# A change to a kernel

A Trainium2 kernel in raw Bass. Each change is traced through the code before it is run; then its result is given, and at the end why.

## The inputs

From the reference program:

~~~python
D_MODEL = 2048
BATCH = 1
SEQ = 256
DEPTH = 1
DEC_BATCH = 1
DEC_SEQ = 32
PAST_LEN = 128
CHUNK = 64
HEAD_DIM = 64
H_A = 12
KV_A = 4
H_IDX = 8
D_IDX = 64
TOPK_MAX = 256
H_B = 10
KV_B = 2
WINDOW = 128
B_PREV = WINDOW // CHUNK
H_C = 10
C_PREV = 8
C_REACH = C_PREV * CHUNK
C_MAX_REL = 256
D_MIX = (H_A + H_B + H_C) * HEAD_DIM
D_FF = 5504
N_BUCKETS = 32
T5_MAX_DIST = 1024
EPS = 1e-6
NEG = -1e30
ATTN_SCALE = HEAD_DIM ** -0.5
IDX_SCALE = (H_IDX * D_IDX) ** -0.5
SPLIT_WIDTHS = (H_A * HEAD_DIM, KV_A * HEAD_DIM, KV_A * HEAD_DIM, H_IDX * D_IDX, D_IDX, H_IDX,
                H_B * HEAD_DIM, KV_B * HEAD_DIM, KV_B * HEAD_DIM,
                H_C * HEAD_DIM, H_C * HEAD_DIM, H_C * HEAD_DIM)
D_IN = sum(SPLIT_WIDTHS)
kernel_name = 'hybrid_streaming_encoder_step'
_drawn_inputs = setup_inputs
def setup_inputs(seed: int = 0) -> dict:
    key = jax.random.key(seed)
    ks = jax.random.split(key, 20)
    nrm = lambda k, shape, s: jax.random.normal(k, shape, jnp.float32) * s
    n_b = min(WINDOW, PAST_LEN)
    n_c = min(C_REACH, PAST_LEN)
    return {
        'x_prompt': nrm(ks[0], (BATCH, SEQ, D_MODEL), 1.0),
        'x_sample': nrm(ks[1], (DEC_BATCH, DEC_SEQ, D_MODEL), 1.0),
        'cache_a_k': nrm(ks[2], (DEPTH, DEC_BATCH, PAST_LEN, KV_A, HEAD_DIM), 1.0),
        'cache_a_v': nrm(ks[3], (DEPTH, DEC_BATCH, PAST_LEN, KV_A, HEAD_DIM), 1.0),
        'cache_a_kidx': nrm(ks[4], (DEPTH, DEC_BATCH, PAST_LEN, D_IDX), 1.0),
        'cache_b_k': nrm(ks[5], (DEPTH, DEC_BATCH, n_b, KV_B, HEAD_DIM), 1.0),
        'cache_b_v': nrm(ks[6], (DEPTH, DEC_BATCH, n_b, KV_B, HEAD_DIM), 1.0),
        'cache_c_k': nrm(ks[7], (DEPTH, DEC_BATCH, n_c, H_C, HEAD_DIM), 1.0),
        'cache_c_v': nrm(ks[8], (DEPTH, DEC_BATCH, n_c, H_C, HEAD_DIM), 1.0),
        'w_in': nrm(ks[9], (DEPTH, D_MODEL, D_IN), D_MODEL ** -0.5),
        'w_out': nrm(ks[10], (DEPTH, D_MIX, D_MODEL), D_MIX ** -0.5),
        'qk_norm': 1.0 + nrm(ks[11], (DEPTH, 6, HEAD_DIM), 0.01),
        'sinks': nrm(ks[12], (DEPTH, H_B), 0.5),
        'c_rel_bias': nrm(ks[13], (DEPTH, 2 * C_MAX_REL + 1, H_C), 0.1),
        't5_rel_bias': nrm(ks[14], (N_BUCKETS, H_A + H_B), 0.1),
        'norm_gains': 1.0 + nrm(ks[15], (DEPTH, 3, D_MODEL), 0.01),
        'w_ffn_gate': nrm(ks[16], (DEPTH, 2, D_MODEL, D_FF), D_MODEL ** -0.5),
        'w_ffn_up': nrm(ks[17], (DEPTH, 2, D_MODEL, D_FF), D_MODEL ** -0.5),
        'w_ffn_down': nrm(ks[18], (DEPTH, 2, D_FF, D_MODEL), D_FF ** -0.5),
    }
def setup_inputs(seed=0):
    import zlib
    import numpy as np
    out = dict(_drawn_inputs(seed))
    spreads = {}
    factors = {'qk_norm': 5.254, 'sinks': 8.0, 'c_rel_bias': 7.729, 't5_rel_bias': 4.903}
    for name, (base, spread) in spreads.items():
        noise = np.random.default_rng([zlib.crc32(name.encode()), seed]).standard_normal(out[name].shape)
        drawn = base * np.exp(spread * noise) if base else spread * noise
        out[name] = __import__('jax').numpy.asarray(drawn.astype(out[name].dtype))
    for name, factor in factors.items():
        out[name] = (out[name] * factor).astype(out[name].dtype)
    return out
~~~

## The kernel

This version passes the check below. Parts that the changes do not touch are left out, as marked.

~~~python
from contextlib import ExitStack
import numpy as np
import concourse.bass as bass
from concourse import mybir
ALU = mybir.AluOpType
ACT = mybir.ActivationFunctionType
AX_X = mybir.AxisListType.X
F32 = mybir.dt.float32
F32R = mybir.dt.float32r
P = 128
HD = 64
CHUNK = 64
H_A, KV_A, H_IDX, H_B, KV_B, H_C = 12, 4, 8, 10, 2, 10
T5_BUCKETS, T5_MAX_DIST, C_MAX_REL = 32, 1024, 256
EPS = 1e-6
NEG = -1e30
TAKEN = -3e38
ATTN_SCALE = HD ** -0.5
IDX_SCALE = (H_IDX * HD) ** -0.5
VEC = 3 * P
def t5_onehot():
    nb = T5_BUCKETS // 2
    exact = nb // 2
    rel = 127 - np.arange(VEC)
    n = np.abs(rel)
    nf = np.maximum(n, exact).astype(np.float32)
    large = exact + (np.log(nf / np.float32(exact)) / np.float32(np.log(T5_MAX_DIST / exact))
                     * np.float32(nb - exact)).astype(np.int32)
    bucket = np.where(rel > 0, nb, 0) + np.where(n < exact, n, np.minimum(large, nb - 1))
    return (np.arange(T5_BUCKETS)[:, None] == bucket[None, :]).astype(np.float32)
def in_columns():
    widths = (H_A, KV_A, KV_A, H_IDX, 1, H_IDX / HD, H_B, KV_B, KV_B, H_C, H_C, H_C)
    starts = [0]
    for w in widths:
        starts.append(starts[-1] + int(w * HD))
    qa, ka, va, qi, ki, wi, qb, kb, vb, qc, kc, vc, end = starts
    def whole(start):
        return np.arange(start, start + P)
    def heads(a, b):
        return np.concatenate([np.arange(a, a + HD), np.arange(b, b + HD)])
    strips = [whole(qi + i * P) for i in range(4)] + [whole(ki)] + [whole(ka + i * P) for i in range(4)] + [whole(kb), whole(vb)]
    for i in range(5):
        strips += [whole(kc + i * P), whole(qc + i * P), heads(qb + i * HD, qb + (5 + i) * HD), whole(vc + i * P)]
    for i in range(3):
        strips += [heads(qa + (s * 6 + i) * HD, qa + (s * 6 + 3 + i) * HD) for s in range(2)]
    return np.concatenate(strips)
def out_rows():
    pairs = [(6 * g + i, 6 * g + 3 + i) for g in range(2) for i in range(3)]
    pairs += [(H_A + i, H_A + 5 + i) for i in range(5)]
    pairs += [(H_A + H_B + 2 * i, H_A + H_B + 2 * i + 1) for i in range(5)]
    return np.concatenate([np.arange(h * HD, (h + 1) * HD) for pair in pairs for h in pair])
def in_strips(w):
    k, n = w.shape
    return w.reshape(k // P, P, n // P, P).transpose(2, 1, 0, 3).reshape(n, k // P, P)
class Phase:
    def __init__(self, name, strips, tiles, n0, ld0, **more):
        self.name, self.strips, self.tiles, self.n0, self.ld0 = name, strips, tiles, n0, ld0
        self.more = more
def plan_phases(d_tiles, f_tiles):
    phases, n, ld = [], 0, 0
    thirds = [f_tiles - 2 * (f_tiles // 3), f_tiles // 3, f_tiles // 3]
    def add(name, strips, tiles, **more):
        nonlocal n, ld
        phases.append(Phase(name, strips, tiles, n, 0 if name == "wo" else ld, **more))
        n += strips
        ld += 0 if name == "wo" else strips
    for ffn in range(2):
        f0 = 0
        for t, size in enumerate(thirds):
            add("up", 2 * size, d_tiles, ffn=ffn, f0=f0, size=size, first=t == 0)
            add("down", d_tiles, size, ffn=ffn, f0=f0, size=size, last=t == 2)
            f0 += size
        if ffn == 0:
            add("prep", 11, d_tiles)
            add("cb", 20, d_tiles)
            add("a", 6, d_tiles)
            add("wo", d_tiles, 16)
    for a, b in zip(phases, phases[1:]):
        a.next = b
    phases[-1].next = None
    return phases
def encoder_step(nc, x, cak, cav, caki, cbk, cbv, cck, ccv, w_in, w_out, qk_norm, sinks, c_bias, t5_bias,
                 w_gate, w_up, w_down, onehot,
                 yt, pak, pav, paki, pbk, pbv, pck, pcv, sak, sav, saki, sbk, sbv, sck, scv):
    T_P, T_S = pav.shape[2], sav.shape[2]
    D = w_out.shape[0]
    PAST = cav.shape[2]
    D_FF = w_gate.shape[1]
    NT = T_P + T_S
    DT, FT = D // P, D_FF // P
    assert T_P == 2 * P and T_S == 32 and PAST == P and w_out.shape[1:] == (16, P)
    assert cbv.shape[2] == P and ccv.shape[2] == P
    C_ROW = c_bias.shape[1]
    K_P, K_S = T_P // 4, (PAST + T_S) // 4
    phases = plan_phases(DT, FT)
    thirds = [p.more["size"] for p in phases if p.name == "up"][:3]
    ctx = ExitStack()
    with ctx:
        def sb(name, shape, dt=F32, scope=ctx):
            return scope.enter_context(nc.sbuf_tensor(name, shape, dt))
        def sem(name):
            return ctx.enter_context(nc.semaphore(name))
        x_room = sb("gains_and_x", [P, 3 * DT + DT * NT])
        g_cols = x_room[:, 0:3 * DT]
        xT = x_room[:, 3 * DT:3 * DT + DT * NT].rearrange("p (k n) -> p k n", n=NT)
        def right_sides(name, tiles, scope=ctx, tail=0):
            room = sb(name, [P, 2 * tiles * TILE + tail], F32R, scope)
            spread = room[:, PAD:PAD + 2 * tiles * TILE].rearrange("p (t a b) -> p t a b", a=NT // BLOCK, b=APART)[:, :, :, 0:BLOCK]
            return spread[:, 0:tiles], spread[:, tiles:2 * tiles], room
        def blocks(row):
            return row.rearrange("p (a b) -> p a b", b=BLOCK)
        BLOCK, APART, TILE, PAD = 72, 80, 320, 24
        h_hi, h_lo, _ = right_sides("h_hi_and_lo", DT, tail=64)
        raw = [sb(f"raw{s}", [P, 16, P]) for s in range(2)]
        w_hi = [sb(f"w_hi{s}", [P, 16, P], F32R) for s in range(2)]
        w_lo = [sb(f"w_lo{s}", [P, 16, P], F32R) for s in range(2)]
        with ExitStack() as scope:
            below_second = sb("below_second", [P, 2, NT], F32, scope)
            raw_second = [sb(f"raw_second{s}", [P, 16, P], F32, scope) for s in range(2)]
        with ExitStack() as ffn_scope:
            gu_hi, gu_lo, gu_room = right_sides("gu_hi_and_lo", thirds[0], ffn_scope, tail=PAD)
        o_hi, o_lo, o_room = right_sides("o_hi_and_lo", 16, tail=PAD)
        ident = sb("ident", [P, P])
        mean_d = sb("mean_d", [P, P])
        mean_hd = sb("mean_hd", [P, P])
        mean_hd2 = sb("mean_hd2", [P, 2])
        eps = sb("eps", [P, 1])
        qk_cols = sb("qk_cols", [P, 6])
        sink_rows = sb("sink_rows", [P, 2, 5])
        neg_sinks = sb("neg_sinks", [P, 2, 5])
        rstd = sb("rstd", [P, NT])
        table_first = sb("table_first", [P, 3])
        warm = gu_room[:, 0:512]
        KEYS = T_P + PAST + T_S
        kt_a = sb("kt_a", [P, 2, KEYS])
        kt_b = sb("kt_b", [P, KEYS])
        kt_i = sb("kt_i", [P, KEYS])
        kc_cache = sb("kc_cache", [P, 5, P])
        v_a = sb("v_a", [P, 4, 2 * P])
        v_b = sb("v_b", [P, 4, P])
        WIDE = T_P + P
        z_v_wide = sb("z_v", [P, WIDE])
        q_wide = [sb(f"q_n{s}", [P, WIDE]) for s in range(2)]
        with ExitStack() as scope:
            x_sq = sb("x_sq", [P, DT, NT], F32, scope)
        with ExitStack() as scope:
            g_act = sb("g_act", [P, NT], F32, scope)
            g_sig = sb("g_sig", [P, NT], F32, scope)
            u_act = sb("u_act", [P, NT], F32, scope)
            gu = sb("gu", [P, NT], F32, scope)
            y_t = [sb(f"y_t{s}", [P, NT], F32, scope) for s in range(2)]
        z_prep = sb("z_prep", [P, 10, NT])
        z_q = [sb(f"z_q{s}", [P, NT]) for s in range(2)]
        z_k = sb("z_k", [P, NT])
        z_v = z_v_wide[:, 0:NT]
        zw = z_v[HD:HD + H_IDX, :]
        q_n = [q[:, 0:NT] for q in q_wide]
        sq = sb("sq", [P, NT])
        sq_room = z_prep[:, 4:8, :].rearrange("p k n -> p (k n)")
        sq_wide = [sq_room[:, at:at + WIDE] for at in (0, NT, NT + WIDE)]
        sq_set = [t[:, 0:NT] for t in sq_wide]
        key_hi, key_lo = (o_room[:, t * TILE + PAD:t * TILE + PAD + NT] for t in (5, 16 + 5))
        sqx = sq
        sd_x = z_k
        sd = sb("sd", [P, NT + 12])
        rinv = sb("rinv", [P, NT])
        v_c = sb("v_c", [P, 4, P])
        kt_c = sb("kt_c", [P, KEYS])
        sumsq = kt_c[:, 0:NT]
        with ExitStack() as scope:
            t5_rows = sb("t5_rows", [T5_BUCKETS, H_A + H_B], F32, scope)
            hot = sb("hot", [T5_BUCKETS, VEC], F32, scope)
        s_buf = [sb(f"s_buf{s}", [P, 2, T_P]) for s in range(2)]
        s_buf += [z_prep[:, 0:2, 0:T_P], z_prep[:, 2:4, 0:T_P]]
        p_t = [sb(f"p_t{r}", [P, 4, P]) for r in range(3)]
        vec_t5 = p_t[1][0:H_A + H_B, 0:VEC // P, :].rearrange("p k n -> p (k n)")
        first_rows = p_t[0][:, 0:3, :].rearrange("p k n -> p (k n)")
        bias_rev = [sb(f"bias_rev{s}", [P, 2, T_P]) for s in range(2)]
        idx_acc = [first_rows[:, 0:2 * P], first_rows[:, 2 * P:3 * P], sb("idx_acc2", [P, PAST + T_S])]
        a_mask = [sb(f"a_mask{r}", [P, n]) for r, n in enumerate((2 * P, P, PAST + T_S))]
        nmax = [sb(f"nmax{s}", [P, 2]) for s in range(2)]
        snk = [sb(f"snk{s}", [P, 2]) for s in range(2)]
        esnk = [sb(f"esnk{s}", [P, 2]) for s in range(2)]
        esum = [sb(f"esum{s}", [P, 2]) for s in range(2)]
        einv = [sb(f"einv{s}", [P, 2]) for s in range(2)]
        q_scale = sb("q_scale", [P, 12])
        w_tok = sb("w_tok", [P, 3, H_IDX])
        top8 = sb("top8", [P, 8])
        psum = [ctx.enter_context(nc.psum_tensor(f"bank{b}", [P, 512], F32)) for b in range(8)]
        bank_w = psum[0:2]
        bank_s = psum[2:4]
        bank_t = psum[4:6]
        bank_o = psum[6]
        bank_m = psum[7]
        vec_dram = nc.dram_tensor("bias_vectors", (H_A + H_B, VEC), F32, kind="Internal").ap()
        ld = [sem("strip_loaded0"), sem("strip_loaded1")]
        ld_wo = [sem("wo_strip_loaded0"), sem("wo_strip_loaded1")]
        ld_half = [sem("wo_half_strip_loaded0"), sem("wo_half_strip_loaded1")]
        hi_rdy = sem("w_hi_ready")
        lo_rdy = sem("w_lo_ready")
        used = sem("strip_multiplied")
        evac = sem("product_read")
        part_used = sem("wo_strip_half_multiplied")
        x_in = [sem(f"x_piece_loaded{c}") for c in range(5)]
        t5_in = sem("t5_table_and_places_loaded")
        small_in = sem("small_inputs_loaded")
        cache_in = sem("key_caches_loaded")
        vcache_in = sem("v_cache_loaded")
        pool_built = sem("pool_constants_cleared")
        consts = sem("constants_built")
        pads_rdy = sem("unused_rows_and_columns_cleared")
        t5_done = sem("t5_vectors_multiplied")
        t5_rdy = sem("t5_vectors_copied")
        vec_out = sem("bias_vectors_stored")
        first_in = [sem(f"first_pair_piece_loaded{i}") for i in range(9)]
        first_hi = sem("first_pair_piece_hi_ready")
        first_lo = sem("first_pair_piece_lo_ready")
        second_hi = sem("second_pair_first_quarter_hi_ready")
        second_lo = sem("second_pair_first_quarter_lo_ready")
        second_in = [sem("second_pair_strip_loaded0"), sem("second_pair_strip_loaded1")]
        warm_rdy = sem("warm_tile_set")
        x_sq_rdy = sem("first_x_squares_ready")
        sqx_rdy = sem("x_squares_ready")
        acc_rdy = sem("x_squares_summed")
        hhi_rdy = sem("h_hi_ready")
        hlo_rdy = sem("h_lo_ready")
        rstd_rdy = sem("x_rstd_ready")
        sig_rdy = sem("silu_ready")
        gu_rdy = sem("gated_ready")
        guh_rdy = sem("gated_hi_ready")
        gul_rdy = sem("gated_lo_ready")
        m_done = sem("misc_bank_written")
        m_free = sem("misc_bank_read")
        sq_rdy = sem("squares_ready")
        rinv_rdy = sem("inverse_norm_ready")
        qk_rdy = sem("key_tile_normalized")
        set_sq = sem("set_squares_ready")
        key_sq = sem("key_squares_and_upper_part_ready")
        kinv_rdy = sem("key_inverse_norm_ready")
        scale_rdy = sem("query_scales_ready")
        qn_rdy = sem("queries_placed")
        qk_done = sem("scores_done")
        s_add = sem("scores_biased")
        mx_raw = sem("sink_max_step")
        sum_sunk = sem("sink_added")
        mx_rdy = sem("neg_max_ready")
        e_rdy = sem("exponentials_ready")
        r_rdy = sem("inverse_sums_ready")
        p_rdy = sem("probabilities_ready")
        t_done = sem("probabilities_transposed")
        c_done = sem("transposed_copied")
        pv_done = sem("unit_output_done")
        ohi_rdy = sem("output_hi_ready")
        olo_rdy = sem("output_lo_ready")
        bias_ld = [sem("bias_loaded0"), sem("bias_loaded1")]
        bias_rdy = sem("bias_ready")
        window_msk = sem("bias_window_masked")
        kc_rdy = sem("c_key_cache_placed")
        vc_ld = sem("c_value_cache_loaded")
        v_out = sem("v_rows_stored")
        k_out = sem("keys_stored")
        misc_out = sem("cache_tails_stored")
        iq_done = sem("index_products_done")
        irelu = sem("index_relu_done")
        iacc = sem("index_scores_summed")
        mask_rdy = sem("selection_ready")
        y_out = [sem("y_stored0"), sem("y_stored1")]
        y_half = sem("last_y_first_rows_ready")
        pe_passed = sem("narrow_product_begins")
        pool_passed = sem("pool_passed_wait")
        dve_link = sem("vector_step")
        block = ctx.enter_context(nc.Block())
        FIRST = [(0, slice(0, 2)), (0, slice(2, 4)), (1, slice(0, 4)), (0, slice(4, 8)), (1, slice(4, 8)),
                 (0, slice(8, 12)), (0, slice(12, 16)), (1, slice(8, 12)), (1, slice(12, 16))]
        def x_piece(i):
            return [at for at, (s, _) in enumerate(FIRST) if s == 0].index(i)
        def first_no(i):
            return sum(k.stop < DT for _, k in FIRST[:i + 1])
        def early_bank(n):
            return psum[2 + n] if isinstance(n, int) and n < 4 else None
        TOK = [slice(P, 2 * P), slice(0, P), slice(T_P, NT)]
        FULL = [slice(P, 2 * P), slice(0, P), slice(T_P, WIDE)]
        ROWS = [P, P, T_S]
        NKEY = [T_P, P, PAST + T_S]
        KEY0 = [0, 0, T_P]
        CONSTS = 2
        PADS = 7
        IN_STRIP = {"prep": 0, "cb": 11, "a": 31}
        def strip_no(ph, j, s):
            return j * 2 + (ph.n0 + s)
        def buf(ph, s):
            return (ph.n0 + s) % 2
        def raw_tile(ph, j, s):
            n = strip_no(ph, j, s)
            return raw_second[s] if isinstance(n, int) and n in (2, 3) else raw[buf(ph, s)]
        def strip_landed(eng, ph, j, s):
            n = strip_no(ph, j, s)
            if isinstance(n, int) and n in (2, 3):
                eng.wait_ge(second_in[s], 32)
                return
            eng.wait_ge(ld[buf(ph, s)], j * 32 + ((ph.ld0 + s) // 2 * 32 - 32))
        def half_tiles(ph, half):
            return (slice(0, 8), slice(8, ph.tiles))[half ^ (ph.name == "wo")]
        def following(ph, j, s):
            if ph.name == "prep" and j * 2 + s == ph.strips - 1:
                return ph.next, 0, 0
            if s == 0:
                return ph, j, 1
            if isinstance(j, int) and j == ph.strips // 2 - 1 and ph.name != "prep":
                return (ph.next, 0, 0) if ph.next else None
            return ph, j + 1, 0
        def bodies(eng, ph, body, peel_first=False, strips=2):
            count = ph.strips // strips
            start = int(peel_first)
            for j in range(start):
                body(j)
            with eng.Fori(start, count - 1) as i:
                body(i)
            body(count - 1)
        idx_units = [(r, t) for r in range(3) for t in range(4)]
        PREP_ITEMS = {
            5: [("w",), ("i", 0), ("i", 1)],
            6: [("i", 2), ("i", 3)],
            7: [("n", "ka0"), ("i", 4), ("t", 0, 0, 1)],
            8: [("n", "ka1"), ("k", "ki"), ("i", 5), ("i", 6)],
            9: [("v", "va0"), ("k", "ka0"), ("i", 7), ("i", 8), ("t", 0, 1, 4)],
            10: [("v", "va1"), ("k", "ka1"), ("i", 9), ("i", 10), ("t", 0, 4, 7)],
            11: [("n", "kb"), ("v", "vb"), ("i", 11)],
            12: [("k", "kb"), ("t", 0, 7, 8), ("t", 1, 0, 3)],
            13: [("t", 1, 3, 8)],
            14: [("s",), ("t", 2, 0, 2)],
        }
        misc_no, norm_no, kout_no, vout_no = {}, {}, {}, {}
        at = 1 + 1
        for step in range(5, 15):
            for it in PREP_ITEMS[step]:
                if it[0] in "nvws":
                    misc_no[it] = at
                    at += 1
                if it[0] == "n":
                    norm_no[it] = len(norm_no)
                if it[0] == "k":
                    kout_no[it] = len(kout_no)
                if it[0] == "v":
                    vout_no[it] = len(vout_no)
        PREP_MISC = range(1 + 1, at)
        def misc_bank(m):
            return bank_o if isinstance(m, int) and m in PREP_MISC and m % 2 == 0 else bank_m
        KEY_NORMS = len(norm_no)
        MISC_CB, MISC_CB0 = 2, at
        MISC_A0 = MISC_CB0 + 4 * MISC_CB
        MISC_A1 = MISC_A0 + 2
        MISC_END = MISC_A1 + 2 * 2 + 1
        VOUT_PREP, KOUT_PREP = len(vout_no), len(kout_no)
        def norm_source(name):
            kt, z, g = {"ka0": (kt_a[:, 0, :], z_prep[:, 0, :], 1), "ka1": (kt_a[:, 1, :], z_prep[:, 1, :], 1),
                        "kb": (kt_b[:, :], z_prep[:, 8, :], 3), "kc": (kt_c[:, :], z_k[:, :], 5)}[name]
            return z, g, [(kt[:, 0:T_P], slice(0, T_P), slice(0, P)), (kt[:, T_P + PAST:KEYS], slice(T_P, NT), slice(0, P))]
        def scale_no(kind, b, p):
            return b + 1 if kind == "cb" else b * 2 + (p - 4)
        PAIR_TILE = {"c": 11, "b": 6}
        phase = {p.name: p for p in phases if p.name not in ("up", "down")}
        def set_squares(b, which):
            return b * 3 + (which + 1)
        def cb_splits(ph, i):
            ahead = [(ph, i * 2 + 1, 0), (ph, i * 2 + 1, 1)]
            return ahead + [(ph, i * 2 + 2, s) if not isinstance(i, int) or i < 4 else (ph.next, 0, s) for s in range(2)]
        RUN0 = 4 * 6
        def run_scored(v):
            return (2 * v, 2 * v + 1) if 0 <= v < 12 else ()
        def run_outputs(v):
            group, part = divmod(v - 2, 3)
            return [group * 6 + u for u in ((0, 1), (2,), (3, 4, 5))[part]] if v >= 2 else []
        def run_sums(v):
            if v < 2 or v % 3 == 1 or v > 9:
                return None
            p = 1 if v % 3 == 0 else 0
            body = 4 + v // 3 if p else 5 + v // 3
            return MISC_A0 + 1 + (body - 5) * 2 + p, body, p
        def run_tile(body, p):
            return (PAIR_TILE["b"] if p else PAIR_TILE["c"]) + 4 if body == 4 else body - 5 + 3 * p
        def run_strip(x):
            return (phase["a"], x // 2, x % 2) if x < 6 else (phase["wo"], (x - 6) // 2, x % 2)
        def s_slot(U, u):
            return (U + u) % 4 if isinstance(U, int) and U >= RUN0 else u % 2
        def wo_bank(j, s):
            return (bank_m, bank_s[1])[s] if isinstance(j, int) and j == 1 else None
        def split_no(ph, j, s, half):
            if ph.name == "wo" and isinstance(j, int) and j == 1:
                return strip_no(ph, 1, 0) * 2 + (1 + s + 2 * half)
            return strip_no(ph, j, s) * 2 + (half + 1)
        def a_squares(b, p):
            return b * 2 + (5 + p + 1)
        def copied_by_act(k):
            return k % 2 == 1
        def scale_col(p, r):
            return 4 * p + 2 * r if r < 2 else 8 + 2 * p
        @block.sync
        def _(sp):
            def pieces(ph, j, s):
                half = [slice(0, 8), slice(8, ph.tiles)]
                m = ph.more
                if ph.name == "up":
                    w, row = (w_gate if s == 0 else w_up)[m["ffn"]], j * P + m["f0"] * P
                elif ph.name == "down":
                    w, row = w_down[m["ffn"]][:, m["f0"]:m["f0"] + m["size"], :], j * 2 * P + s * P
                elif ph.name == "wo":
                    w, row = w_out, j * 2 * P + s * P
                else:
                    w, row = w_in, j * 2 * P + (IN_STRIP[ph.name] + s) * P
                return [(raw_tile(ph, j, s)[:, k, :], w[bass.ds(row, P), k, :]) for k in half]
            def load(ph, j, s, what=None, landed=None):
                n = strip_no(ph, j, s)
                if isinstance(n, int) and n in (4, 5):
                    sp.wait_ge(lo_rdy, (n - 3) * 2)
                elif not (isinstance(n, int) and n < 4):
                    sp.wait_ge(lo_rdy, n * 2 - 2)
                for dst, src in what or pieces(ph, j, s):
                    sp.dma_start(dst, src).then_inc(landed or ld[buf(ph, s)], 16)
# ... lines 420 to 466 left out
        def wo_landed(j):
            if isinstance(j, int) and j < 2:
                return 32 * (j + 1)
            return j * 32 + 16
        @block.tensor
        def _(pe):
            def products(ph, j, s, rhs, ks, n, first_k, last_k, when=None, bank=None):
                for k in ks:
                    if when:
                        when(k)
                    hi, lo = (t[:, ::-1, ::-1] for t in rhs(k))
                    b = buf(ph, s)
                    out = blocks((bank or bank_w[b])[:, 0:NT])[:, ::-1, ::-1]
                    pe.matmul(out, w_hi[b][:, k, :], hi, start=(k == first_k), stop=False)
                    pe.matmul(out, w_lo[b][:, k, :], hi, start=False, stop=False)
                    mm = pe.matmul(out, w_hi[b][:, k, :], lo, start=False, stop=(k == last_k))
                return mm
# ... lines 484 to 503 left out
            def h_rhs(k):
                return h_hi[:, k, :, :], h_lo[:, k, :, :]
            def gu_rhs(k):
                return gu_hi[:, k, :, :], gu_lo[:, k, :, :]
            def o_rhs(k):
                return o_hi[:, k, :, :], o_lo[:, k, :, :]
            def misc_begin(m):
                if isinstance(m, int) and m in PREP_MISC:
                    pe.wait_ge(m_free, m - 1)
                elif not (isinstance(m, int) and m == 0):
                    pe.wait_ge(m_free, m)
            def x_norm(index):
                pe.wait_ge(acc_rdy, DT * (index + 1))
                misc_begin([0, 1, MISC_END][index])
                pe.matmul(bank_m[:, 0:NT], mean_d[:, :], sumsq[:, :], start=True, stop=True).then_inc(m_done, 1)
            def head_sum(m, q):
                pe.wait_ge(sq_rdy, q + 1)
                misc_begin(m)
                pe.matmul(misc_bank(m)[:, 0:NT], mean_hd[:, :], sq[:, :], start=True, stop=True).then_inc(m_done, 1)
            def set_sums(m, squares_done, keys, pairs):
                pe.wait_ge(set_sq, squares_done)
                misc_begin(m)
                if keys:
                    pe.matmul(misc_bank(m)[:, 0:NT], mean_hd[:, :].bitcast(F32R), key_hi, start=True, stop=False)
                    pe.matmul(misc_bank(m)[:, 0:NT], mean_hd[:, :].bitcast(F32R), key_lo, start=False, stop=True)
                for p in pairs:
                    for r in range(3):
                        c = NT + scale_col(p, r)
                        mm = pe.matmul(misc_bank(m)[:, c:c + 2], sq_wide[1 + p][:, FULL[r]], mean_hd2[:, :], start=True, stop=True)
                mm.then_inc(m_done, 1)
            def turn_rows(m, tile, width=T_S):
                misc_begin(m)
                for t in range(2):
                    pe.transpose(misc_bank(m)[:, t * P:(t + 1) * P], tile[:, t * P:(t + 1) * P], ident[:, :])
                pe.transpose(misc_bank(m)[0:width, 2 * P:3 * P], tile[:, T_P:T_P + width], ident[:, :]).then_inc(m_done, 1)
            def settled():
                pe.sem_inc(pe_passed, 1)
            def scores(U, r, b, q, kt, paired):
                if not (paired and b == 1) and not (isinstance(U, int) and U < 1):
                    pe.wait_ge(s_add, U)
                if r == 2:
                    settled()
                for c in range(2):
                    half = slice(c * HD, (c + 1) * HD)
                    mm = pe.matmul(bank_s[c][:, b * T_P:b * T_P + NKEY[r]], q[half, FULL[r]],
                                   kt[half, KEY0[r]:KEY0[r] + NKEY[r]], start=True, stop=True)
                mm.then_inc(qk_done, 1)
# ... lines 551 to 587 left out
                def sc(u):
                    p, r = divmod(u, 3)
                    if r == 0:
                        pe.wait_ge(qn_rdy, body * 2 + (p + 1))
                        if p == 0:
                            pe.wait_ge(qk_rdy, body + (KEY_NORMS + 1))
                    if u == 2:
                        pe.wait_ge(kc_rdy, body + 1)
                    scores(U + u, r, u % 2, q_wide[p], kt[p], True)
                def tp(u):
                    turn_p(U + u, u % 3, u % 2, u % 2)
                def pv(u):
                    p, r = divmod(u, 3)
                    if u == 0:
                        pe.wait_ge(m_free, turn + 1)
                        pe.wait_ge(vc_ld, body * 16 + 16)
                    out_v(U + u, r, pr + p, v[p])
# ... lines 605 to 641 left out
                    def when(k):
                        if k == order[8]:
                            pe.wait_ge(lo_rdy, split_no(ph, j, s, 1))
# ... lines 645 to 672 left out
                def sc(g):
                    body, u = 4 + g // 6, g % 6
                    p, r = divmod(u, 3)
                    if r == 0:
                        pe.wait_ge(qn_rdy, body * 2 + (p + 1))
                    if g == 0:
                        pe.wait_ge(qk_rdy, body + (KEY_NORMS + 1))
                    if g == 2:
                        pe.wait_ge(kc_rdy, body + 1)
                    kt = (kt_c, kt_b)[p] if body == 4 else kt_a[:, p, :]
                    scores(RUN0 + g, r, g % 2, q_wide[p], kt, True)
                def tp(g):
                    turn_p(RUN0 + g, g % 3, g % 2, s_slot(RUN0, g))
                def pv(g):
                    body, u = 4 + g // 6, g % 6
                    p, r = divmod(u, 3)
                    if g == 0:
                        pe.wait_ge(m_free, MISC_A0 + 1)
                        pe.wait_ge(vc_ld, body * 16 + 16)
                    out_v(RUN0 + g, r, body * 2 + p, (v_c, v_b)[p] if body == 4 else v_a[:, :, p * P:(p + 1) * P])
# ... lines 693 to 718 left out
            def prep_items(step):
                for it in PREP_ITEMS.get(step, []):
# ... lines 721 to 728 left out
                    elif it[0] == "w":
                        misc_begin(misc_no[it])
                        pe.wait_ge(evac, phase["prep"].n0 + 5)
                        for t, (a, b) in enumerate(((0, P), (P, 2 * P), (2 * P, NT))):
                            mm = pe.transpose(misc_bank(misc_no[it])[0:b - a, t * H_IDX:(t + 1) * H_IDX], zw[:, a:b], ident[HD:HD + H_IDX, HD:HD + H_IDX])
                        mm.then_inc(m_done, 1)
                    elif it[0] == "i":
# ... lines 736 to 746 left out
            def keep_warm(count):
                for _ in range(count):
                    pe.matmul(bank_m[:, :], warm[:, 0:P], warm, start=True, stop=True)
            def t5_vectors():
                pe.wait_ge(t5_in, 32)
                pe.matmul(bank_o[0:H_A + H_B, 0:VEC], t5_rows[:, :], hot[:, :], start=True, stop=True).then_inc(t5_done, 1)
# ... lines 753 to 760 left out
                    def when(k, s=s):
                        if s == 0:
                            pe.wait_ge(hlo_rdy, k + 1)
# ... lines 764 to 770 left out
            def h_when(index):
                def when(k):
                    pe.wait_ge(hlo_rdy, DT * index + k + 1)
                return when
# ... lines 775 to 794 left out
                    def gu_when(k, g=gated, last=last):
                        if k == 0:
                            pe.wait_ge(gul_rdy, g + last)
                        if k == last:
                            pe.wait_ge(gul_rdy, g + last + 1)
# ... lines 800 to 815 left out
                    def cb_body(i, ph=ph):
                        m = i * MISC_CB + (MISC_CB0 - MISC_CB)
                        pe.wait_ge(evac, i * 4 + ph.n0)
                        attention(i - 1, m, lambda j: strip(ph, i * 2 + j // 2, j % 2, h_rhs),
                                  (m + 1, set_squares(i, 2), True, (0, 1)))
# ... lines 821 to 824 left out
        def v_place(name):
            if name == "vb":
                cols = slice(0, P)
                flat = lambda t: t[0, 0].rearrange("t h d -> t (h d)")
                return v_b, cols, flat(pbv), flat(sbv)[P - T_S:P], 1
            t = int(name[2])
            cols = slice(t * P, (t + 1) * P)
            flat = lambda x: x[0, 0].rearrange("t h d -> t (h d)")[:, cols]
            return v_a, cols, flat(pav), flat(sav), 0
        def k_place(name):
            if name == "ki":
                return kt_i[0:HD, :], paki, saki, 0
            if name == "kb":
                return kt_b, pbk, sbk[:, P - T_S:P], P
            t = int(name[2])
            rows = slice(t * P, (t + 1) * P)
            return kt_a[:, t, :], pak[rows, :], sak[rows, :], 0
        @block.scalar
        def _(act):
# ... lines 844 to 872 left out
            def h_tile(index, j):
                H = j + DT * index
                act.wait_ge(acc_rdy, H)
                act.activation(sqx[:, :], xT[:, j, :], ACT.Square).then_inc(sqx_rdy, 1)
                h_upper(index, j)
            def h_upper(index, j):
                act.activation(h_hi[:, j, :, :], blocks(xT[:, j, :]), ACT.Copy, scale=g_cols[:, bass.ds(j + index * DT, 1)]).then_inc(hhi_rdy, 1)
            def x_norm(index):
                m = [0, 1, MISC_END][index]
                act.wait_ge(m_done, m + 1)
                if index:
                    act.wait_ge(rstd_rdy, index)
                act.activation(sd_x[:, :], bank_m[:, 0:NT], ACT.Sqrt, bias=eps[:, :]).then_inc(m_free, 1)
            def squares(z, n_done):
                act.wait_ge(evac, n_done)
                act.activation(sq[:, :], z, ACT.Square).then_inc(sq_rdy, 1)
            def deviation(m, q):
                act.wait_ge(m_done, m + 1)
                if not (isinstance(q, int) and q == 0):
                    act.wait_ge(rinv_rdy, q)
                act.activation(sd[:, 0:NT], misc_bank(m)[:, 0:NT], ACT.Sqrt, bias=eps[:, :]).then_inc(m_free, 1)
# ... lines 894 to 908 left out
            def place_v(m, v, cols):
                act.wait_ge(m_done, m + 1)
                act.activation(v[:, 0:2, cols], misc_bank(m)[:, 0:2 * P].rearrange("p (t c) -> p t c", t=2), ACT.Copy)
                act.activation(v[0:T_S, 3, cols], misc_bank(m)[0:T_S, 2 * P:3 * P], ACT.Copy).then_inc(m_free, 1)
            def exps(U, u, sink, sign=1.0):
                b, r = u % 2, u % 3
                m, n, slot = ROWS[r], NKEY[r], s_slot(U, u)
                act.wait_ge(mx_rdy, U + u + 1)
                for c in range(2):
                    a = act.activation(s_buf[slot][0:m, c, 0:n], s_buf[slot][0:m, c, 0:n], ACT.Exp, bias=nmax[b][0:m, c:c + 1], scale=sign,
                                       accum_out=esum[b][0:m, c:c + 1])
                if sink:
                    a = act.activation(esnk[b][0:m, :], snk[b][0:m, :], ACT.Exp)
                a.then_inc(e_rdy, 1)
# ... lines 923 to 935 left out
            def out_hi(U, p, tile):
                act.wait_ge(pv_done, U + (3 * p + 3))
                act.activation(o_hi[:, tile, :, :], blocks(bank_o[:, 0:NT]), ACT.Copy).then_inc(ohi_rdy, 1)
            def prep_items(step):
                for it in PREP_ITEMS.get(step, []):
# ... lines 941 to 949 left out
                    elif it[0] == "w":
                        act.wait_ge(m_done, misc_no[it] + 1)
                        act.activation(w_tok[:, 0:2, :], misc_bank(misc_no[it])[:, 0:2 * H_IDX].rearrange("p (t c) -> p t c", t=2), ACT.Copy)
                        act.activation(w_tok[0:T_S, 2, :], misc_bank(misc_no[it])[0:T_S, 2 * H_IDX:3 * H_IDX], ACT.Copy).then_inc(m_free, 1)
                    elif it[0] == "i":
                        u = it[1]
# ... lines 956 to 963 left out
            def attention_pairs(body, turn, splits, tiles, sums):
                U = body * 6
# ... lines 966 to 1025 left out
            def x_squares(half):
                k = slice(8 * half, 8 * half + 8)
                act.activation(x_sq[:, k, :], xT[:, k, :], ACT.Square).then_inc(x_sq_rdy, 1)
# ... lines 1029 to 1033 left out
            for ph in phases:
                if ph.name == "up":
                    F0 = sum(p.more["size"] for p in phases[:phases.index(ph)] if p.name == "up")
                    def body(j, ph=ph, F0=F0):
                        F = j + F0
# ... lines 1039 to 1067 left out
                    def store_y(k, s):
                        act.wait_ge(evac, k + (ph.n0 + 1))
                        act.dma_start(yt[bass.ds(k * P, P), :], y_t[s][:, :]).then_inc(y_out[s], 16)
# ... lines 1071 to 1096 left out
                    def body(j, ph=ph):
                        split(following(ph, j, 0))
                        if isinstance(j, int) and j == 0:
                            x_norm(1)
                        split(following(ph, j, 1))
# ... lines 1102 to 1109 left out
                    def body(i, ph=ph):
                        m = i * MISC_CB + (MISC_CB0 - MISC_CB)
                        attention_pairs(i - 1, m, cb_splits(ph, i), (i + (PAIR_TILE["c"] - 1), i + (PAIR_TILE["b"] - 1)),
                                        (m + 1, i, True, (0, 1)))
# ... lines 1114 to 1123 left out
        def _(dve):
            steps = [0]
            def link(ins):
                steps[0] += 1
                ins.then_inc(dve_link, 1)
                dve.wait_ge(dve_link, steps[0])
# ... lines 1130 to 1145 left out
            def h_tile(index, j):
                H = j + DT * index
                dve.wait_ge(sqx_rdy, H + (1 - DT))
                dve.wait_ge(acc_rdy, H)
                dve.tensor_tensor(sumsq[:, :], sumsq[:, :], sqx[:, :], ALU.add).then_inc(acc_rdy, 1)
                dve.wait_ge(hhi_rdy, H + 1)
                dve.scalar_tensor_tensor(h_lo[:, j, :, :], blocks(xT[:, j, :]), g_cols[:, bass.ds(j + index * DT, 1)],
                                         h_hi[:, j, :, :].bitcast(F32), ALU.mult, ALU.subtract).then_inc(hlo_rdy, 1)
            def x_norm(index, n):
                m = [0, 1, MISC_END][index]
                dve.wait_ge(m_free, m + 1)
                if n:
                    dve.wait_ge(evac, n)
                dve.reciprocal(rstd[:, :], sd_x[:, :]).then_inc(rstd_rdy, 1)
                dve.wait_ge(rstd_rdy, index + 1)
            def read(n, b, dst, rows=slice(0, P), cols=slice(0, NT)):
                dve.wait_ge(used, n + 1)
                return dve.tensor_tensor(dst, (early_bank(n) or bank_w[b])[rows, cols], rstd[rows, cols], ALU.mult)
            def finish(name, m, q):
                z, gain, places = norm_source(name)
                dve.wait_ge(m_free, m + 1)
                if not (isinstance(q, int) and q == 0):
                    dve.wait_ge(qk_rdy, q)
                dve.reciprocal(rinv[:, :], sd[:, 0:NT]).then_inc(rinv_rdy, 1)
                dve.wait_ge(rinv_rdy, q + 1)
                for dst, cols, rows in places:
                    ins = dve.scalar_tensor_tensor(dst, z[rows, cols], qk_cols[rows, gain:gain + 1], rinv[rows, cols], ALU.mult, ALU.mult)
                ins.then_inc(qk_rdy, 1)
# ... lines 1174 to 1189 left out
            def smax(kind, body, u):
                U = body * 6
# ... lines 1192 to 1247 left out
            def out_lo(body, p, tile):
                dve.wait_ge(ohi_rdy, body * 2 + (p + 1))
                dve.tensor_tensor(o_lo[:, tile, :, :], blocks(bank_o[:, 0:NT]), o_hi[:, tile, :, :].bitcast(F32), ALU.subtract).then_inc(olo_rdy, 1)
# ... lines 1251 to 1268 left out
                def unit(g):
                    return ("cb" if g < 6 else "a"), 4 + g // 6, g % 6
                def part(x, half):
                    split(run_strip(x), (half,))
                def scales(m, p, body):
                    set_inverses(m, body, False, (p,))
                def whole(j, t):
                    dve.wait_ge(qn_rdy, j * 2 + (9 + t))
                    read(phase["a"].n0 + j * 2 + t, buf(phase["a"], t), z_q[t][:, :]).then_inc(evac, 1)
# ... lines 1278 to 1308 left out
            def prep_items(step):
                for it in PREP_ITEMS.get(step, []):
# ... lines 1311 to 1314 left out
                    elif it[0] == "i":
# ... lines 1316 to 1321 left out
                        for c in range(2):
                            w = w_tok[0:m, [1, 0, 2][r], 2 * t + c:2 * t + c + 1]
                            acc = idx_acc[r][0:m, :]
                            if t == 0 and c == 0:
# ... lines 1326 to 1352 left out
            def first_piece(i):
                s, k = FIRST[i]
                def lower(t):
                    dve.wait_ge(hhi_rdy, t + 1)
                    dve.scalar_tensor_tensor(h_lo[:, t, :, :], blocks(xT[:, t, :]), g_cols[:, t:t + 1], h_hi[:, t, :, :].bitcast(F32),
                                             ALU.mult, ALU.subtract).then_inc(hlo_rdy, 1)
                if s == 0:
# ... lines 1360 to 1372 left out
            def x_sums():
                dve.wait_ge(x_sq_rdy, 2)
                for n in (8, 4, 2):
                    link(dve.tensor_tensor(x_sq[:, 0:n, :], x_sq[:, 0:n, :], x_sq[:, n:2 * n, :], ALU.add))
                dve.tensor_tensor(sumsq[:, :], x_sq[:, 0, :], x_sq[:, 1, :], ALU.add).then_inc(acc_rdy, DT)
            def place_others():
                dve.wait_ge(t5_done, 1)
                dve.tensor_copy(vec_t5[:, :], bank_o[0:H_A + H_B, 0:VEC]).then_inc(t5_rdy, 1)
                dve.wait_ge(small_in, 16 * 3)
                link(dve.tensor_scalar(neg_sinks[:, :, :].rearrange("p a b -> p (a b)"), sink_rows[:, :, :].rearrange("p a b -> p (a b)"),
                                       -1.0, None, ALU.mult))
            for i in range(len(FIRST)):
                first_piece(i)
            for ph in phases:
                if ph.name == "up":
                    F0 = sum(p.more["size"] for p in phases[:phases.index(ph)] if p.name == "up")
                    def body(j, ph=ph, F0=F0):
                        F = j + F0
# ... lines 1391 to 1474 left out
                elif ph.name == "prep":
                    def body(j, ph=ph):
                        n = strip_no(ph, j, 0)
                        split(following(ph, j, 0))
                        if isinstance(j, int) and j == 0:
                            x_norm(1, ph.n0)
                        read(n, buf(ph, 0), z_prep[:, 4 + j * 2, :]).then_inc(evac, 1)
                        split(following(ph, j, 1))
                        read(n + 1, buf(ph, 1), z_prep[:, 4 + j * 2 + 1, :]).then_inc(evac, 1)
# ... lines 1484 to 1487 left out
                    b = buf(ph, 0)
                    read(n, b, zw, rows=slice(HD, HD + H_IDX))
                    for copy in range(2):
                        for cols, first in ((slice(0, T_P), 0), (slice(T_P, NT), T_P + PAST)):
# ... lines 1492 to 1511 left out
                        def whole(t):
                            if t == 0:
                                dve.wait_ge(qk_rdy, i + KEY_NORMS)
                            elif t < 3:
                                dve.wait_ge(qn_rdy, i * 2 + (t - 2))
                            else:
                                dve.wait_ge(m_done, m + 1)
                            read(n + t, buf(ph, t % 2), zs[t][:, :]).then_inc(evac, 1)
# ... lines 1520 to 1539 left out
            def settled():
                pool.sem_inc(pool_passed, 1)
# ... lines 1542 to 1551 left out
            def windows(first, step, count, apart):
                return bass.AP(vec_dram.tensor, first * VEC, [[step * VEC, count], [1, P], [apart * VEC, 2], [1, T_P]])
# ... lines 1554 to 1571 left out
            def place_c_cache(i):
                pool.tensor_copy(kt_c[:, T_P:T_P + PAST], kc_cache[:, i, :]).then_inc(kc_rdy, 1)
                pool.wait_ge(kc_rdy, i + 1)
                settled()
                pool.dma_start(v_c[:, 2, :], ccv_t[:, bass.ds(i * P, P)]).then_inc(vc_ld, 16)
            ccv_t = ccv[0, 0].rearrange("t h d -> t (h d)")
            def place_q(b, p, n_done, number, gain):
                z = z_q[p]
                square(z, 1 + p, n_done, number)
                if not (isinstance(b, int) and b == 0):
                    pool.wait_ge(qk_done, b * 6 + (3 * p - 3))
                    settled()
                pool.tensor_scalar(q_n[p][:, :], z[:, :], qk_cols[:, gain:gain + 1], ATTN_SCALE, ALU.mult, ALU.mult).then_inc(qn_rdy, 1)
                pool.wait_ge(qn_rdy, b * 2 + (p + 1))
                settled()
            def key_squares(b, n_done):
                pool.wait_ge(evac, n_done)
                settled()
                pool.tensor_tensor(sq_set[0], z_k[:, :], z_k[:, :], ALU.mult).then_inc(key_sq, 1)
                pool.wait_ge(key_sq, b * 2 + 1)
                settled()
                pool.tensor_copy(key_hi, sq_set[0]).then_inc(key_sq, 1)
                pool.wait_ge(key_sq, b * 2 + 2)
                settled()
                pool.tensor_tensor(key_lo, sq_set[0], key_hi.bitcast(F32), ALU.subtract).then_inc(set_sq, 1)
                pool.wait_ge(set_sq, set_squares(b, 0))
                settled()
            def square(z, which, n_done, number):
                pool.wait_ge(evac, n_done)
                settled()
                pool.tensor_tensor(sq_set[which], z[:, :], z[:, :], ALU.mult).then_inc(set_sq, 1)
                pool.wait_ge(set_sq, number)
                settled()
            def store_v(m, v, cols, prompt, sample, first):
                pool.wait_ge(m_free, m + 1)
                settled()
                pool.dma_start(prompt.rearrange("(t p) c -> p t c", p=P), v[:, first:2, cols]).then_inc(v_out, 16)
                pool.dma_start(sample, v[0:T_S, 3, cols]).then_inc(v_out, 16)
            def store_k(kt, prompt, sample, first):
                pool.dma_start(prompt, kt[:, first:T_P]).then_inc(k_out, 16)
                pool.dma_start(sample, kt[:, T_P + PAST:KEYS]).then_inc(k_out, 16)
            flat = lambda x: x[0, 0].rearrange("t h d -> t (h d)")
            def store_c(m, i):
                cols = bass.ds(i * P, P)
                store_v(m, v_c, slice(0, P), flat(pcv)[:, cols], flat(scv)[P - T_S:P, cols], 0)
                pool.wait_ge(qk_rdy, i + (KEY_NORMS + 1))
                settled()
                store_k(kt_c, pck[cols, :], sck[cols, P - T_S:P], 0)
# ... lines 1620 to 1673 left out
_INS = ["x_prompt", "x_sample", "cache_a_k", "cache_a_v", "cache_a_kidx", "cache_b_k", "cache_b_v", "cache_c_k", "cache_c_v",
        "w_in", "w_out", "qk_norm", "sinks", "c_rel_bias", "t5_rel_bias", "norm_gains", "w_ffn_gate", "w_ffn_up", "w_ffn_down"]
def kernel(**inputs):
# ... lines 1677 to 1680 left out
    def add_input(name, a):
        a = np.ascontiguousarray(a)
        arrays[f"in_{name}"] = a
        args.append(nc.dram_tensor(f"in_{name}", a.shape, mybir.dt.from_np(a.dtype), kind="ExternalInput").ap())
# ... lines 1685 to 1709 left out
    args.append(nc.dram_tensor("out_y", (width, seq + dec), F32, kind="ExternalOutput").ap())
    for i, (t, h, d) in enumerate(outs):
        args.append(nc.dram_tensor(f"out_{i}", (h * d, t) if i in keys else (depth, batch, t, h, d), F32, kind="ExternalOutput").ap())
# ... lines 1713 to 1722 left out
~~~

## The check

Each version is built for the chip and then run in the instruction-level simulator with its race detector on. The run must end, and the outputs must be finite and agree with the reference within bounds. A version can fail by a data race, a semaphore race, a deadlock, NaN or inf, wrong values, a read of memory that it has not written, or a refusal by the build. The simulator fills memory that was never written with NaN and refuses most reads of bytes that still belong to an earlier tile. The race detector takes semaphore waits and drains, with what follows from them, as order. Queue order serves between TensorE's matmuls and transposes, except in the row-tile case below; on another engine it does not order a compute instruction's write after an earlier compute instruction's read, whatever the distance. It also counts as data races, when nothing orders them, two engines on one PSUM bank and 32-partition quadrant, reads included; two matmuls from different row tiles of one tiling mode into one bank and quadrant; and two Pool instructions in which different Q7 cores both read or both write the same 16 partitions, the cores being counted from each operand's start partition. A wait on an engine's compute instruction covers its earlier compute instructions. Most reads of SBUF or PSUM bytes last written under another tensor's name are refused, padding included.

## Change 1, to the kernel above

~~~diff
--- before.py
+++ after.py
@@ -109,7 +109,7 @@
             return spread[:, 0:tiles], spread[:, tiles:2 * tiles], room
         def blocks(row):
             return row.rearrange("p (a b) -> p a b", b=BLOCK)
-        BLOCK, APART, TILE, PAD = 72, 80, 320, 24
+        BLOCK, APART, TILE, PAD = 36, 40, 320, 40
         h_hi, h_lo, _ = right_sides("h_hi_and_lo", DT, tail=64)
         raw = [sb(f"raw{s}", [P, 16, P]) for s in range(2)]
         w_hi = [sb(f"w_hi{s}", [P, 16, P], F32R) for s in range(2)]
~~~

### Trace

1. The diff has one hunk, one line. BLOCK goes 72→36, APART 80→40, TILE stays 320, PAD 24→40. Touched: the strided views `h_hi/h_lo`, `gu_hi/gu_lo`, `o_hi/o_lo`, the sizes of `gu_room` and `o_room` (`tail=PAD`), the windows `key_hi/key_lo`, and every `blocks(...)` view, PSUM outputs included. No semaphore, bank or wait changes.

2. Does the rearrange still divide? NT = 256+32 = 288. Old: a = 288//72 = 4, 4·80 = 320. New: a = 288//36 = 8, 8·40 = 320. `"p (t a b) -> p t a b"` covers 2·tiles·320 elements exactly, and `[:, :, :, 0:BLOCK]` keeps 8·36 = 288 values per tile.

3. Do the views stay inside the rooms? The slice is `PAD:PAD + 2*tiles*TILE`.
   - h: 40+10240 = 10280, room 10240+64 = 10304; 24 elements remain.
   - gu: FT = 5504/128 = 43, thirds 15, 14, 14; 40+9600 = room 9640.
   - o: 40+10240 = room 10280.
   The fixed `tail=64` was the one place PAD could overrun; 40 is below it.

4. Do writers and readers pair the same elements? `h_upper` writes `h_hi[:, j, :, :]`, shape [128,8,36], from `blocks(xT[:, j, :])`, also [128,8,36]. `h_tile` on the vector engine uses the same shapes for `h_lo`. In `products`, `t[:, ::-1, ::-1]` reads column 287 first and descends; `out` is `blocks(bank[:,0:NT])[:, ::-1, ::-1]`, also descending from 287. Element a·36+b goes to PSUM column a·36+b, for a = 0, a middle 4 and 7. Values do not move.

5. Are the operands legal? Each has partition plus two free dimensions, 8·36 = 288 ≤ 512 columns, and output in one 2 KiB bank. Start PAD·4 = 160 bytes and steps of 160 bytes are multiples of 4, which is the alignment the Trainium skill's SBUF page asks for. The innermost count 36 is even. The three matmuls still cover the same 288 columns, so accumulation is unchanged.

6. `key_hi` is `o_room[:, 5*320+40 : +288]` = 1640..1928; `key_lo` is 21·320+40 = 6760..7048. Tile slots 5 and 21 are 1640..1960 and 6760..7080. Both windows stay inside their slots, not touching tile 4, 6, 20 or 22. The pool engine writes all 288 under `o_room` before `set_sq`, for which `set_sums` waits. The smaller gaps inside are overwritten too, so no gap byte is read unwritten.

7. Do aliases shift? `below_second` is 0..576 and `raw_second` 576..2624 and 2624..4672 of the shared space. gu tile 0 moves from 24..336 to 40..356, tile 1 from 344..656 to 360..676, tile 8 from 2584 to 2600, tile 14 from 4504 to 4520. Each meets the same buffers as before: tile 0 both halves of `below_second`, tile 1 its second half and `raw_second0`, tile 8 both raws, tile 14 `raw_second1`. The first gu lower tile starts at 4840, past 4672. No new pair of buffers overlaps. `warm`, 0:512, is unchanged.

8. Across gu→o→gu, both rooms start at the same base with one PAD, and each strided read covers exactly the positions its own tile write covers, so no gap byte under another name enters a read.

9. Space, in floats per partition after scopes close: x_room 4656, h 10304, raw and weights 12288, o_room 10280, constants 704, key/value tiles 3840, z_v and q_n 1152, z_prep through kt_c 5548, s_buf through top8 4352. Sum 53124 = 212496 bytes. Old 212432. The SBUF page gives about 208 KiB = 212992 usable. Even rounding each small tensor to 32 bytes adds about 400, giving 212896. The growth is 64 bytes; it fits under this count, by a thin margin. Scoped tensors stay below what covers them: gu_room 9640 < 10280, x_sq 4608 < 5548.

10. Lines inside `first_piece`, `split`, the gating body and the pad clearing are left out; a literal 72 or 4 there cannot be seen, and nothing printed holds one.

11. Ranking: no fault follows from the printed lines. The riskiest access is `key_hi`, contiguous inside a blocked room, closed by `t * TILE + PAD` with 288 < 320. The allocation margin is the residual risk. The forecast is a pass.

Verdict before the run: it passes the check (chance of passing: 86 in 100).

### Result

The version was refused by the build.

~~~text
AssertionError: ran out of SBUF while allocating tensor w_tok (dt.float32[128, 3, 8]); need 96B, have 80B (base=229264, top=229344)
  line 1713, in kernel: encoder_step(nc, *args)
  line 187, in encoder_step: w_tok = sb("w_tok", [P, 3, H_IDX])
  line 100, in sb: return scope.enter_context(nc.sbuf_tensor(name, shape, dt))
~~~

## Trying a fix

The message says that `w_tok` needs 96 B while 80 B lie between base=229264 and top=229344. After it `top8` still needs 8·4 = 32 B, so the version is at least 96 + 32 - 80 = 48 B too long. Raising PAD from 24 to 40 set this off: `o_room`, sized `2 * tiles * TILE + tail` with `tail=PAD`, grew by 16 floats, 64 B. Before it, at most 16 B were free. Step 9 counted this growth but overestimated the room. A repair has to free at least 48 B and keep the new blocks and pad. `h_hi_and_lo` has that space: its view ends at 40 + 10240 = 10280, its room at 10304, and its room handle is discarded. With `tail=PAD`, as in the other two rooms, the 24 unused floats, 96 B, go.

~~~diff
--- before.py
+++ after.py
@@ -111,5 +111,5 @@
             return row.rearrange("p (a b) -> p a b", b=BLOCK)
         BLOCK, APART, TILE, PAD = 36, 40, 320, 40
-        h_hi, h_lo, _ = right_sides("h_hi_and_lo", DT, tail=64)
+        h_hi, h_lo, _ = right_sides("h_hi_and_lo", DT, tail=PAD)
         raw = [sb(f"raw{s}", [P, 16, P]) for s in range(2)]
         w_hi = [sb(f"w_hi{s}", [P, 16, P], F32R) for s in range(2)]
~~~

The slice of h needs exactly PAD floats beyond `2 * tiles * TILE`, so it still fits. The 96 B saved are twice these 48 B, and `top8` should end below the top. Every later tensor moves down by the same 96 B, a multiple of 32, so the scoped tensors overlap as before. What remains is a left-out line that counts on the old block layout, which the build refusal would have hidden; this is a modest risk. Chance of passing: 88 in 100.

The patched version passed the check.

The run confirms that the freed 96 bytes let the allocator place every tensor and that the new layout passes the check; the patched version was not run on a chip. The patch cures the fault and gives up only spare floats behind the view of `h_hi_and_lo`, no part of the change. Setting `PAD` back to 24 under the new blocks would free 64 bytes, but drop part of the change; no run tested it.

## Why change 1 failed

Tensors that are live together must fit one partition's room, less what the allocator keeps back; the Trainium skill's SBUF page gives that room only approximately. Before the change the unscoped tensors, `o_room` with its smaller tail among them, just fitted. `gu_room` also takes `tail=PAD`, but it is scoped and smaller than `o_room`, so its growth cost nothing.

On a chip. The build refuses this version, so no program exists and nothing reaches a chip.

The trace in hindsight. Step 9 went wrong. It formed 212496 bytes, rounded to 212896, and set that against "about 208 KiB = 212992 usable" as if the SBUF page's ≈208 KiB were exact to the byte. The recount confirms both sums, but 96 bytes of margin rest on an approximate limit. The message's numbers show the real room is smaller: the sizes before `w_tok` sum to 212368, while the base is 16896 higher, or 512 more than 16 KiB, and the top is 32 below 224 KiB. Those 544 bytes exceed the 496 that the unrounded sum left under 212992. How the 512 divide between rounding and reserve is not shown; the base is no multiple of 32, so the message does not confirm the rounding to 32 bytes.

Printed code gave every size and the growth of 64 bytes; the 544 bytes that the allocator takes beyond the sizes and 16 KiB are not in it. Step 11 did name the allocation margin as the residual risk but still forecast a pass. Step 3 holds, and its 24 floats left over in the room of `h` are what the patched version takes away.

To carry over. When a change enlarges any tensor in a nearly full SBUF, here through a padding constant that also sets a `tail`, add up the sizes of the tensors live together and do not treat the page's ≈208 KiB as an exact limit: a margin of a few hundred bytes against it proves nothing.
